# A change to a kernel

A Trainium2 kernel in raw Bass. Each change is traced through the code before it is run; then its result is given, and at the end why.

## The inputs

From the reference program:

~~~python
D_MODEL = 1024
BATCH = 1
SEQ = 256
DEPTH = 2
GRID_W = 64
CTX_LEN = 256
EPS = 1e-6
A_WIDTH = 512
A_CONV = 3
B_HEADS = 4
B_DK = 128
B_DV = 128
B_CONV = 3
B_CHUNK = 64
B_QK = B_HEADS * B_DK
B_VW = B_HEADS * B_DV
IN_EVEN = 3 * A_WIDTH + 2 * B_QK + 2 * B_VW + 4 * B_HEADS
MIX_EVEN = A_WIDTH + B_VW
C_HEADS = 8
C_Q_LORA = 384
C_KV_LORA = 256
C_NOPE = 128
C_ROPE = 64
C_VDIM = 128
C_QBLOCK = 128
IN_ODD = C_Q_LORA + C_KV_LORA + C_ROPE
MIX_ODD = C_HEADS * C_VDIM
ROPE_BASE = 10000.0
P_HEADS = 8
P_NKEYS = 128
P_NEXP = P_NKEYS * P_NKEYS
P_DKEY = 128
P_TOPK = 16
P_BLOCK = 128
N_EVEN = (DEPTH + 1) // 2
N_ODD = DEPTH // 2
kernel_name = 'hybrid_conv_deltanet_mla_peer_dit'
~~~

The reference program's inputs, by name, type and shape:

~~~text
x: float32 [1, 256, 1024]
c: float32 [1, 1024]
ctx: float32 [1, 256, 1024]
c_ctx: float32 [1024]
w_mod: float32 [2, 1024, 6144]
b_mod: float32 [2, 6144]
norm1: float32 [2, 1024]
norm2: float32 [2, 1024]
ev_w_in: float32 [1, 1024, 3600]
ev_a_conv: float32 [1, 3, 512]
ev_qkv_conv: float32 [1, 3, 1536]
ev_a_log: float32 [1, 2, 4]
ev_dt_bias: float32 [1, 2, 4]
ev_o_norm: float32 [1, 128]
ev_w_out: float32 [1, 1024, 1024]
od_w_in: float32 [1, 1024, 704]
od_q_norm: float32 [1, 384]
od_kv_norm: float32 [1, 256]
od_w_uq: float32 [1, 384, 1536]
od_w_ukv: float32 [1, 256, 2048]
od_w_out: float32 [1, 1024, 1024]
p_w_q: float32 [2, 1024, 1024]
p_keys: float32 [2, 8, 2, 128, 64]
p_u: float32 [2, 16384, 1024]
p_v: float32 [2, 16384, 1024]
norm_f: float32 [1024]
~~~

## The kernel

This version passes the check below. Parts that the changes do not touch are left out, as marked.

~~~python
from contextlib import ExitStack
import numpy as np
import concourse.bass as bass
from concourse import mybir
F32 = mybir.dt.float32
U32 = mybir.dt.uint32
ALU = mybir.AluOpType
ACT = mybir.ActivationFunctionType
AX = mybir.AxisListType.X
P = 128
D = 1024
KT = D // P
NTOK = 4
EPS = 1e-6
HB = 4
DK = 128
# ... lines 17 to 20 left out
PH = 8
NKEY = 128
TOPK = 16
GRID_W = 64
LEVELS = [1, 2, 4, 8, 16, 32, 64]
IDENT, ONES, LE, GT, GE, LT = range(6)
NCONST = 6
BLOCK_LEVELS = LEVELS[:-1]
NMASK = 2 * len(BLOCK_LEVELS) + 3
RING = 8
NSLOT = RING + 1
# ... lines 32 to 39 left out
        self.sem = sem
        self.events = list(events)
        self.at = {e: i + 1 for i, e in enumerate(self.events)}
        assert len(self.at) == len(self.events)
        self.done = 0
    def count(self, event):
        return self.at[event]
    def mark(self, ins, event):
        assert self.events[self.done] == event, (self.events[self.done], event)
        self.done += 1
        ins.then_inc(self.sem, 1)
class Steps:
    def __init__(self, eng, sem):
        self.eng, self.sem, self.n = eng, sem, 0
# ... lines 54 to 74 left out
def both_chunks(chunk, s):
    def later(q):
        yield from blank(SECOND_CHUNK)
# ... lines 78 to 84 stand in the diff
        yield y
        if y is not PART:
            n += 1
            if n % PACE == 0:
                yield
def beside(main, rest, part=lambda n: None):
    n = N_COLUMNS
    for i, _ in enumerate(y for y in main if y is not PART):
        for _ in range(2):
            for y in rest:
                if y is not PART:
                    break
        if i >= MODS_FROM and n < len(MODS):
            part(n)
            n += 1
    assert n == len(MODS)
# ... lines 101 to 129 left out
def mixer_groups(s, g):
    tiles = (2 * s, 2 * s + 1)
    def chunk(q):
# ... lines 133 to 145 left out
        for n in ("KS", "vT", "QS", "kT", "vnew", "intraV", "dS"):
            g.extend((n, q, d) for d in range(2))
# ... lines 148 to 158 stand in the diff
        for h in range(PH):
            g += [("q0", s, h)] + ([("s0", tiles[h % 2], h // 2 - 1)] if h >= 2 else [])
        g += [("s0", t, 3) for t in tiles]
# ... lines 162 to 171 left out
def part_stage(s):
    scores, outputs, turns = s // 3 if s % 3 == 0 else -1, (s - 6) // 3 if s % 3 == 0 else -1, -1
# ... lines 174 to 176 left out
def early_groups(g):
# ... lines 178 to 183 left out
    for s in range(PART_STAGES):
        scores, outputs, turns = part_stage(s)
# ... lines 186 to 197 left out
def late_groups(g):
# ... lines 199 to 203 left out
    g += [("out1", 3, 0), ("out1", 3, 1)] + pair(2, 2) + pair(2, 3)
# ... lines 205 to 212 stand in the diff
        whole(stages)
    beside(mixer_groups(0, first), rest_groups(0, first))
    for names in WOVEN:
# ... lines 216 to 221 left out
    late_groups(second)
# ... lines 223 to 228 stand in the diff
def whole(stages):
# ... lines 230 to 232 left out
    last = {3: ("pq", 0, 1), 4: ("pq", 0, 3), 5: ("pq", 0, 5), 1: ("ga", 0, 3), 2: ("ga", 0, 3),
            0: ("bg", 0, 1), 6: ("z", 1)}
# ... lines 235 to 248 left out
def build(nc, T, out):
    with ExitStack() as ctx:
        def sb(name, shape, dt=F32):
            return ctx.enter_context(nc.sbuf_tensor(name, shape, dt))
        def sem(name):
            return ctx.enter_context(nc.semaphore(name))
# ... lines 255 to 258 left out
        small = sb("small", [P, 1024])
        conv_w = sb("conv_w", [P, 16, 3])
        late = sb("late", [P, 1536])
        last_slot = sb("last_slot", [P, 2 * D])
# ... lines 263 to 282 left out
        ps = ctx.enter_context(nc.psum_tensor("ps", [P, 8, 512], F32))
        mods = nc.dram_tensor("mods", (2, 2, 6, D), F32, kind="Internal").ap()
        def const(i):
            return consts[:, i * P:(i + 1) * P]
# ... lines 287 to 290 left out
        def area(at, *shape, of=None):
            n = int(np.prod(shape))
            flat = arena if of is None else of
            assert at + n <= flat.shape[1]
            a = flat[:, at:at + n]
            if len(shape) == 1:
                return a
            names = "abcd"[:len(shape)]
            return a.rearrange(f"p ({' '.join(names)}) -> p {' '.join(names)}",
                               **{k: s for k, s in zip(names[:-1], shape)})
        mod_row = [straight[:, P * k:P * k + P] for k in range(ROWS)]
        norm_row = [diag[:, k, :] for k in range(ROWS)]
        hT = area(0, KT, 512)
# ... lines 304 to 340 left out
        S = area(27648, 2, 512)
        hx2 = area(24576, NTOK, D)
# ... lines 343 to 391 left out
        rstd = small[:, 104:128]
        alog = small[:, 128:136]
        dtb = small[:, 136:144]
        nexpa = small[:, 144:152]
        gdec = small[:, 152:184].rearrange("p (t c) -> p t c", t=NTOK)
        g1 = small[:, 184:216].rearrange("p (t c) -> p t c", t=NTOK)
        g2 = small[:, 216:248].rearrange("p (t c) -> p t c", t=NTOK)
# ... lines 399 to 404 stand in the diff
        def decay_to(d, t):
            at = 8 * d + 4 * (t % 2)
            return expo(t // 2)[:, at:at + 4]
        def decay_rest(d, t):
            at = 16 + 8 * d + 4 * (t % 2)
            return expo(t // 2)[:, at:at + 4]
        def decay_all(d, t):
            at = 32 + 8 * (t % 2) + 4 * d
# ... lines 413 to 428 left out
        product = Order(sem("product_done"), GROUPS)
# ... lines 430 to 438 left out
        row_landed = [sem(f"mod_bias_landed{i}") for i in range(ROWS)]
# ... lines 440 to 444 left out
        bc_landed = {n: sem("landed_" + "_".join(map(str, n))) for n in bc_names}
# ... lines 446 to 450 left out
        ssq_ready = Order(sem("ssq_ready"), norm_events)
        h_ready = Order(sem("h_ready"), norm_events)
        silu_c = sem("silu_c_ready")
        rows_ready = sem("mod_rows_ready")
        rows_zero = sem("mod_rows_zeroed")
# ... lines 456 to 461 stand in the diff
        gate_taken = Order(sem("gate_block_copied"), [(s, b) for s in range(2) for b in range(4)])
# ... lines 463 to 481 left out
        r_ready = Order(sem("r_ready"), pq)
# ... lines 483 to 488 stand in the diff
        lsq_ready = Order(sem("latent_square_ready"), LATENTS)
# ... lines 490 to 499 left out
        slot_landed = [sem(f"slot_landed{k}") for k in range(NSLOT)]
# ... lines 501 to 533 left out
        def out_bank(pe, name):
            bank, before = place_of[name]
            if before:
                pe.wait_ge(bank_free[bank], before)
            return ps[:, bank, :]
        def in_bank(eng, name):
            eng.wait_ge(product.sem, product.count(name))
            return ps[:, bank_of(name), :]
        def free_bank(ins, name):
            ins.then_inc(bank_free[bank_of(name)], 1)
        def taken(eng, name):
            bank, before = place_of[name]
            eng.wait_ge(bank_free[bank], before + 1)
        def sum_banks_taken(pe, count, banks=range(NBANK_SUMS, NBANK)):
# ... lines 548 to 552 left out
        for name, last, slot in LOADS:
# ... lines 554 to 558 left out
        def weights(eng, name):
            slot, use, _ = load_at[name]
            eng.wait_ge(w_landed[slot], 16 * use)
            return weight_slot(slot)
        def load_weight(sp, name, src):
            slot, _, before = load_at[name]
            if before is not None and before[0] == "mod":
                sp.wait_ge(mod_done, MODS.index(before[1:]) + 1)
            elif before is not None:
                sp.wait_ge(product.sem, product.count(before))
            sp.dma_start(weight_slot(slot), src).then_inc(w_landed[slot], 16)
# ... lines 570 to 572 left out
        def load_half(sp, i):
# ... lines 574 to 576 left out
            else:
                sp.wait_ge(product.sem, product.count((("out0", 1, 1), ("q0", 0, 3))[i // 2]))
# ... lines 579 to 616 left out
        def tok(t):
            return slice(t * P, (t + 1) * P)
# ... lines 619 to 624 left out
        def norm_act(act, stage, t, dst, first):
# ... lines 626 to 628 left out
            ssq_ready.mark(nc.scalar.activation(rstd[:, e:e + 1], ssq[:, e:e + 1], ACT.Sqrt, bias=eps_col,
                                                scale=1.0 / D), (stage, t))
        def norm_dve(dve, step, stage, t, dst, gain, shift):
            e = ssq_ready.count((stage, t)) - 1
            dve.wait_ge(ssq_ready.sem, e + 1)
# ... lines 634 to 640 left out
        def norm_pe(pe, stage, t, src):
            pe.wait_ge(h_ready.sem, h_ready.count((stage, t)))
            for half in range(2):
                name = ("ht", stage, t, half)
                bank = out_bank(pe, name)
                for j in range(4):
                    c = 4 * half + j
                    last = nc.tensor.transpose(bank[:, j * P:(j + 1) * P], src[:, c * P:(c + 1) * P], const(IDENT))
                product.mark(last, name)
        def norm_take(eng, copy, stage, t, half, slot, dst=None):
            bank = in_bank(eng, ("ht", stage, t, half))
            free_bank(copy((hT if dst is None else dst)[:, 4 * half:4 * half + 4, tok(slot)], bank.rearrange("p (k t) -> p k t", k=4)),
                      ("ht", stage, t, half))
        def norm_scale_dve(dve, t, dst, stage="m0"):
            e = ssq_ready.count((stage, t)) - 1
            dve.wait_ge(ssq_ready.sem, e + 1)
# ... lines 657 to 665 left out
        def modulated_dve(dve, s, t):
# ... lines 667 to 673 left out
            free_bank(last, ("ht", "m0", t, 1))
        def residual_half(dve, product_name, stage, t, c, gate, rows):
            cols = slice(512 * c, 512 * c + 512)
            bank = in_bank(dve, (product_name, t, c))
            free_bank(nc.vector.tensor_tensor(rows[:, c, :], bank, gate[:, cols], ALU.mult), (product_name, t, c))
            taken(dve, (product_name, t, c))
# ... lines 680 to 685 stand in the diff
                eng.wait_ge(rows_stored[m % 2], 32 * (m // 2 + 1))
        def mixer_dma(sp, s):
            m = MEM[s]
            last = 2 * s + 1
            if s == 1:
                sp.wait_ge(product.sem, product.count(("dS", 3, 1)))
                sp.wait_ge(s_ready.sem, s_ready.count((3, 1)))
# ... lines 693 to 707 stand in the diff
            sp.dma_start(m["keys"], T["keys"][0]).then_inc(bc_landed["keys0", s], 16)
        WEIGHT_STAGES = 5
        def mixer_act(act, s):
            A_, copy = nc.scalar.activation, nc.scalar.copy
            m = MEM[s]
            tiles = (2 * s, 2 * s + 1)
            def take_score(t, j):
                free_bank(copy(m["score"][:, t - 2 * s, 2 * j:2 * j + 2, :],
                               in_bank(act, ("s0", t, j)).rearrange("p (h n) -> p h n", h=2)), ("s0", t, j))
            def chunk(q):
# ... lines 718 to 737 left out
                free_bank(A_(P1s[:, 0:HB, :], over_blocks(in_bank(act, ("P1", q, lv)))[:, 0:HB, :], ACT.Copy,
                             scale=1.0), ("P1", q, lv))
                yield
                bank = over_blocks(in_bank(act, ("XBX", q, lv)))
                for d in range(2):
                    last = A_(corner(Xf, d, 1 - d)[:, HB * d:HB * d + HB, :], bank[rows_of(d), 0:HB, :], ACT.Copy,
                              scale=-1.0)
# ... lines 745 to 757 left out
            for i, t in enumerate(tiles):
                act_step(*[A_(m["osq"][:, i, h * P:(h + 1) * P], m["oacc"][:, i, h * P:(h + 1) * P],
                              ACT.Square, accum_out=ossq[:, 4 * t + h:4 * t + h + 1]) for h in range(HB)])
                osq_ready.mark(A_(orst[:, 4 * t:4 * t + 4], ossq[:, 4 * t:4 * t + 4], ACT.Sqrt, bias=eps_col,
                                  scale=1.0 / DK), t)
            yield
            yield
            def take_yb(t):
                free_bank(copy(m["yb"][:, :, tok(t - tiles[0])], heads(in_bank(act, ("ybT", t)))), ("ybT", t))
            if s == 0:
                yield
# ... lines 769 to 787 stand in the diff
                take_yb(t)
# ... lines 789 to 791 left out
            for i, t in enumerate(tiles):
                norm_act(act, "p0", t, m["hx2"][:, i, :], (x_ready.sem, x_ready.count(("m0", tiles[1]))))
# ... lines 794 to 807 left out
        def mixer_dve(dve, s):
# ... lines 809 to 819 left out
            def take_score(t, j):
                free_bank(V.tensor_copy(m["score"][:, t - 2 * s, 2 * j:2 * j + 2, :],
                                        in_bank(dve, ("s0", t, j)).rearrange("p (h n) -> p h n", h=2)), ("s0", t, j))
# ... lines 823 to 962 left out
            yield
# ... lines 964 to 984 stand in the diff
                yield
            dve.wait_ge(bc_landed["g0", s], 16)
            for t in tiles:
                for c in range(2):
                    yield
                    residual_half(dve, "out0", "m0", t, c, m["gate"], m["rows"])
                    yield
            dve.wait_ge(bc_landed["p0", s], 16)
# ... lines 993 to 998 left out
                norm_take(dve, V.tensor_copy, "p0", t, 1, i, m["hT"])
# ... lines 1000 to 1008 left out
        def accumulate(dst, pairs, first=True, last=True):
            for i, (l, r) in enumerate(pairs):
                ins = nc.tensor.matmul(dst, l, r, start=first and i == 0, stop=last and i == len(pairs) - 1)
            return ins
        def mixer_pe(pe, s):
            M, TR = nc.tensor.matmul, nc.tensor.transpose
# ... lines 1015 to 1033 left out
            def of(n, d):
# ... lines 1035 to 1037 left out
            def kT_(q, d):
                return lambda h: m["qkv"][:, 4 + h, tok(unit(q, d) - 2 * s)]
            def vT_(q, d):
                return lambda h: m["qkv"][:, 8 + h, tok(unit(q, d) - 2 * s)]
            def scores(t, j):
                pe.wait_ge(bc_landed["keys0", s], 16)
# ... lines 1044 to 1050 stand in the diff
            ident = lambda h: const(IDENT)
            def first_scores():
                w = [weights(pe, ("w_out0", s, c)).rearrange("p (k n) -> p k n", k=KT) for c in range(2)]
                pe.wait_ge(ya_ready, 2)
                def from_a(t, c):
                    accumulate(out_bank(pe, ("out0", t, c)), [(m["ya"][:, k, tok(t)], w[c][:, k, :]) for k in range(4)],
                               True, False)
                def from_b(t, c):
                    taken(pe, ("ybT", t))
                    product.mark(accumulate(ps[:, bank_of(("out0", t, c)), :],
                                            [(m["yb"][:, k, tok(t)], w[c][:, 4 + k, :]) for k in range(4)], False, True),
                                 ("out0", t, c))
# ... lines 1063 to 1065 left out
                def first_queries(t, name):
                    wq = weights(pe, ("w_q0", s, 0)).rearrange("p (k n) -> p k n", k=KT)
                    for half in range(2):
                        taken(pe, ("ht", "p0", t, half))
                    bank = out_bank(pe, name)
                    for h in range(2):
# ... lines 1072 to 1096 stand in the diff
                def xy_wait(n, lv):
                    pe.wait_ge(xy_ready[k].sem, xy_ready[k].count((n, q, lv)))
# ... lines 1099 to 1230 left out
        def first_query_of_head(pe, h):
            w = weights(pe, ("w_q0", 0, h // 4)).rearrange("p (k n) -> p k n", k=KT)
            product.mark(accumulate(out_bank(pe, ("q0", 0, h))[:, 0:256],
                                    [(w[:, k, (h % 4) * P:(h % 4 + 1) * P], MEM[0]["hT"][:, k, :]) for k in range(KT)]),
                         ("q0", 0, h))
        def woven_heads_pe(pe):
            m = MEM[0]
            for names in WOVEN:
                for name in names:
                    if name[0] == "q0":
                        first_query_of_head(pe, name[2])
                        continue
                    t, j = name[1:]
# ... lines 1244 to 1250 stand in the diff
                yield
        def woven_heads_act(act):
            copy, m = nc.scalar.copy, MEM[0]
            for names in WOVEN:
# ... lines 1255 to 1268 left out
        def qkv_pe(pe, s):
            M = nc.tensor.matmul
# ... lines 1271 to 1287 left out
            for j in range(6):
# ... lines 1289 to 1296 left out
                if j == 1:
# ... lines 1298 to 1301 left out
                    for n, masks in enumerate((SUM_TO, SUM_REST)):
                        for d in range(2):
                            at = 16 * n + 8 * d
# ... lines 1305 to 1316 left out
        def qkv_act(act, s):
            A_ = nc.scalar.activation
# ... lines 1319 to 1322 left out
            if s:
                act.wait_ge(product.sem, product.count(("q0", 0, 7)))
# ... lines 1325 to 1332 left out
            def softplus():
# ... lines 1334 to 1336 left out
                A_(beta[:, at, :], ab[:, at, 8:16], ACT.Sigmoid).then_inc(sp_act, 1)
                A_(g2[:, at, :], g2[:, at, :], ACT.Exp).then_inc(sp_act, 1)
                if s == 0:
                    A_(nexpa, alog, ACT.Exp).then_inc(sp_act, 1)
                act.wait_ge(sp_act, done + (2 if s else 3))
                A_(g2[:, at, :], g2[:, at, :], ACT.Ln, bias=1.0).then_inc(sp_act, 1)
# ... lines 1343 to 1435 left out
        def rest_pe(pe, s):
            h = MEM[s]["hT0"]
            for b in range(4):
                bank = out_bank(pe, ("ga", s, b))
                for i in range(2):
                    w = w_in_block(pe, s, 1 + i, b)
                    last = accumulate(bank[:, 256 * i:256 * i + 256], [(w[:, k, :], h[:, k, :]) for k in range(KT)])
                    if i == 0:
                        yield
                product.mark(last, ("ga", s, b))
                yield
            for j in range(2):
                bank = out_bank(pe, ("bg", s, j))
                for i in range(2):
                    w = w_in_block(pe, s, 0, 2 * j + i)
                    last = accumulate(bank[:, 256 * i:256 * i + 256], [(w[:, k, :], h[:, k, :]) for k in range(KT)])
                    if i == 0:
                        yield
                product.mark(last, ("bg", s, j))
                yield
            for i in range(2):
                t = 2 * s + i
                bank = out_bank(pe, ("z", t))
                for half in range(2):
                    if s == 0:
                        w = weights(pe, ("w_in", 6))[:, 2048 * half:2048 * half + 2048]
                    else:
                        w = half_weights(pe, 6, half)
                    w = w.rearrange("p (k n) -> p k n", k=4)
                    last = accumulate(bank, [(h[:, 4 * half + k, tok(i)], w[:, k, :]) for k in range(4)],
                                      half == 0, half == 1)
                    if half == 0:
                        yield
                product.mark(last, ("z", t))
                yield
# ... lines 1471 to 1537 left out
        def load_mod_rows(pool, n):
            i, c = MODS[n]
            cols = slice((c % 2) * 512, (c % 2) * 512 + 512)
            for s in range(2):
                pool.dma_start(mod_row[n % ROWS][s:P:32], quarters(T["b_mod"][i, c // 2, cols])).then_inc(
                    row_landed[n % ROWS], 16)
                if is_gain(n):
                    pool.dma_start(norm_row[n % ROWS][s:P:32], quarters(T["norms"][i, c // 6, cols])).then_inc(
                        row_landed[n % ROWS], 16)
        def mod_pe(pe, n):
            w = weights(pe, ("mod",) + MODS[n]).rearrange("p (k g n) -> p k g n", k=KT, g=4)
            if n >= 2:
                pe.wait_ge(mod_taken, n - 1)
                pe.wait_ge(column_taken, min(n - 1, N_COLUMNS))
            for k in range(KT):
                for g in range(4):
                    last = nc.tensor.matmul(ps[32 * g:32 * g + 2, 6 + n % 2, 0:P], sT[:, 2 * k:2 * k + 2],
                                            w[:, k, g, :], start=(k == 0), stop=(k == KT - 1))
            last.then_inc(mod_done, 1)
        def mod_dve(dve, n):
            V = nc.vector
            dve.wait_ge(row_landed[n % ROWS], 32 * sum(1 + is_gain(m) for m in range(n % ROWS, n + 1, ROWS)))
            dve.wait_ge(mod_done, n + 1)
            row = mod_row[n % ROWS]
            V.tensor_tensor(row, ps[:, 6 + n % 2, 0:P], row, ALU.add).then_inc(mod_taken, 1)
            dve.wait_ge(mod_taken, n + 1)
            if is_gain(n):
                dve_step(V.scalar_tensor_tensor(out=row, in0=row, scalar=1.0, in1=norm_row[n % ROWS], op0=ALU.add,
                                                op1=ALU.mult))
            dve.sem_inc(rows_ready, 1)
        def store_mod_rows(pool, n):
            i, c = MODS[n]
            for s in range(2):
                pool.dma_start(quarters(mods[i, s, c // 2, (c % 2) * 512:(c % 2) * 512 + 512]),
                               mod_row[n % ROWS][s:P:32]).then_inc(rows_stored[n % 2], 16)
        def column_pe(pe, n):
            pe.wait_ge(rows_ready, n + 1)
            nc.tensor.transpose(ps[:, 6 + n % 2, P:2 * P], mod_row[n], const(IDENT)).then_inc(column_done, 1)
        def column_dve(dve, n):
            dve.wait_ge(column_done, n + 1)
# ... lines 1578 to 1583 stand in the diff
        def first_block(block):
            @block.sync
            def _(sp):
# ... lines 1587 to 1593 left out
                sp.dma_start(small[:, 672:800], T["w_ab"]).then_inc(w_ab_landed, 16)
# ... lines 1595 to 1605 left out
            def _(pool):
# ... lines 1607 to 1609 left out
                pool.dma_start(const(IDENT), T["consts"][:, 0:P]).then_inc(ident_landed, 16)
# ... lines 1611 to 1618 left out
                nc.gpsimd.memset(straight[:, N_COLUMNS * P:ROWS * P], 0.0).then_inc(rows_zero, 1)
                nc.gpsimd.memset(diag[:, N_COLUMNS:ROWS, :], 0.0).then_inc(rows_zero, 1)
# ... lines 1621 to 1623 left out
                for n in range(len(MODS)):
                    pool.wait_ge(rows_ready, n + 1)
                    store_mod_rows(pool, n)
                    if n:
                        wait_stored(pool, n - 1) if n > 1 else pool.wait_ge(rows_stored[0], 32)
# ... lines 1629 to 1634 stand in the diff
            def _(act):
                act.wait_ge(c_landed, 16)
# ... lines 1637 to 1646 left out
            def _(dve):
                nc.vector.memset(ps[:, 6:8, 0:P], 0.0).then_inc(sums_zero, 1)
# ... lines 1649 to 1657 left out
                whole(qkv_dve(dve, 0))
                dve.sem_inc(slot_free, RING)
# ... lines 1660 to 1666 stand in the diff
                pe.wait_ge(sums_zero, 1)
                mod_pe(pe, 0)
                pe.wait_ge(ident_landed, 16)
                for t in range(2):
                    norm_pe(pe, "m0", t, hbuf0[0][:, t, :])
                for n in range(1, N_COLUMNS):
                    keep_busy(5, 3)
                    mod_pe(pe, n)
                    column_pe(pe, n - 1)
                keep_busy(5, 1)
# ... lines 1677 to 1683 stand in the diff
        TAIL_GROUPS = PAIRS[:SINGLES_FROM // GRP] + [(k,) for k in range(SINGLES_FROM, TOPK)]
        def ends_alone(G):
# ... lines 1686 to 1692 left out
        def straight_sum(T_):
            return ps[:, sum_bank(T_, 0, 0):sum_bank(T_, 0, 0) + 2, :]
        def crossed_sum(T_, i):
            return ps[rows_of(1 - i), sum_bank(T_, 1, 0):sum_bank(T_, 1, 0) + 2, :]
        def by_banks(rows):
            return rows.rearrange("p (a b) -> p a b", a=2)
# ... lines 1699 to 1713 stand in the diff
                        slot = (UNITS_SLOT, 0, 1, 2, 3, 4, 5, 6, RING)[(late - SHORT_HEADS * TOPK) % NSLOT]
                    yield (G, k), slot
                    n += 1
        RING_SLOT = dict(ring_order())
        SLOT_USE, SLOT_LAST, last_in = {}, {}, {}
        for n, (gk, slot) in enumerate(RING_SLOT.items()):
            uses_before, n_before = last_in.get(slot, (0, min(n, RING - 1) - RING))
            SLOT_USE[gk], SLOT_LAST[gk] = uses_before + 1, n_before
            last_in[slot] = (uses_before + 1, n)
# ... lines 1723 to 1728 stand in the diff
                pool.wait_ge(product.sem, product.count(("oT", HC // 2 - 1)))
            nc.gpsimd.indirect_dma_start(
                ring_slot(slot), None, table,
                bass.IndirectOffsetOnAxis(ap=expert_cur[:, par, k:k + 1], axis=0),
            ).then_inc(slot_landed[slot], 16)
# ... lines 1734 to 1738 left out
        def sums_act(act, G, par, j):
# ... lines 1740 to 1743 left out
            act_step(*[nc.scalar.activation(coef[:, par, k:k + 1], acts[:, par, k:k + 1], ACT.Copy,
                                            scale=gate_cur[:, par, k:k + 1])
                       for k in ks])
            act.wait_ge(slot_free, G * TOPK + ks[-1] + 1)
            for k in ks:
                nc.scalar.activation(diag[:, k % RING, :], const(IDENT), ACT.Copy,
                                     scale=coef[:, par, k:k + 1]).then_inc(diag_ready, 1)
        def gate_exp_act(act, G):
            act.wait_ge(gmax_ready, G + 1)
            nc.scalar.activation(gate_exp[:, :], best[:, :], ACT.Exp, bias=gate_stat[:, 0:1],
                                 accum_out=gate_stat[:, 1:2]).then_inc(gexp_ready, 1)
        def head_act(act, G, par, rank_next, between=lambda: None):
# ... lines 1756 to 1762 left out
        def tile_summed(eng, T_):
            eng.wait_ge(slot_free, (T_ + 1) * SLOTS + RING)
# ... lines 1765 to 1772 left out
        def tile_sum_dve(dve, T_, place):
            tile_summed(dve, T_)
            dve.wait_ge(peer_crossed, 2 * T_ + 2)
            if T_ == 0:
                dve.wait_ge(first_sums_kept, 1)
                nc.vector.tensor_tensor(place, place, straight[:, :], ALU.add).then_inc(peer_straight, 1)
            else:
                nc.vector.tensor_tensor(by_banks(place), by_banks(place), straight_sum(T_), ALU.add).then_inc(peer_straight, 1)
# ... lines 1781 to 1783 left out
        def crossed_residual_dve(dve, T_, t):
            dve.wait_ge(bc_landed[f"pg{T_ // 5}",], 16 if T_ == 5 else 32)
            dve.wait_ge(slot_free, (T_ + 1) * SLOTS - TOPK + SINGLES_FROM + RING)
# ... lines 1787 to 1820 left out
        def head_pe(pe, G, between=lambda: None):
            for j, ks in enumerate(groups_of(G)):
# ... lines 1823 to 1827 left out
                pe.wait_ge(diag_ready, G * TOPK + ks[-1] + 1)
# ... lines 1829 to 1889 left out
        RANK_FROM = 9
        RANK_EARLY = TOPK - RANK_FROM
        RANK_STEPS = 14
# ... lines 1893 to 1895 left out
        RANKS = [rank_dve(G, G % 2) for G in range(6 * PH)]
        def rank_steps(rank, first, last):
            for _ in range(first, last):
                next(rank)
        def head_dve(dve, G, place, rank_next, rank_after, between=lambda starts: None, sum_before=lambda: None):
            for k in range(TOPK):
                slot = RING_SLOT[G, k]
                dve.wait_ge(slot_landed[slot], SLOT_USE[G, k] * 16)
# ... lines 1904 to 1921 left out
        def heads_dve(dve, heads, between=lambda starts: None, at_head=lambda G: None):
            first, last = heads[0] // PH, heads[-1] // PH
            ranks = {G: RANKS[G] for G in heads}
            for G in heads:
                T_ = G // PH
                at_head(G)
                head_dve(dve, G, tile_place(T_), ranks.get(G + 1), ranks.get(G + 2), between,
# ... lines 1929 to 1931 left out
            crossed_residual_dve(dve, last, t)
# ... lines 1933 to 1941 stand in the diff
        def peer_residual_dve(dve, layer, t):
            place = tile_place(t + 2 * layer)
            gate = peer_gate1 if layer else peer_gate[:, t // 2, :]
            dve.wait_ge(bc_landed[f"pg{layer}",], 16 if layer else 32)
# ... lines 1946 to 1977 left out
        def turned_act(act, t):
            taken(act, ("mcol",))
            bank = in_bank(act, ("ht", "m1", t, 0))
            for k in range(4):
                last = nc.scalar.activation(hT1[:, k, :], bank[:, k * P:(k + 1) * P], ACT.Identity,
                                            bias=mod_columns1[:, t // 2, 0, k:k + 1],
                                            scale=mod_columns1[:, t // 2, 1, k:k + 1])
# ... lines 1985 to 2046 left out
        def turn_latent_pe(pe, name, t):
            TR = nc.tensor.transpose
            source = {"ckvT": "lkv", "cqT": "lq"}[name]
            pe.wait_ge(lat_ready.sem, lat_ready.count((source, t)))
# ... lines 2051 to 2083 left out
        def early_pe(pe, tiles):
            sums_copied(pe, max(tiles))
            for t in tiles:
                if t == 0:
                    pe.wait_ge(bc_landed["m1",], 32)
# ... lines 2089 to 2108 left out
        def early_act(act, tiles):
            copy = nc.scalar.copy
            for t in tiles:
                if t == 0:
                    free_bank(copy(small[:, 800:832], in_bank(act, ("mcol",))[:, 0:32]), ("mcol",))
                norm_act(act, "m1", t, xn[t], (x_ready.sem, x_ready.count(("p0", max(t, 1)))))
# ... lines 2115 to 2133 left out
        def early_dve(dve, tiles):
            dve.wait_ge(bc_landed["lat",], 48)
# ... lines 2136 to 2154 left out
        SC = float(NOPE + ROPE) ** -0.5
# ... lines 2156 to 2281 left out
        def sums_and_mixer(block):
            table = T["experts0"]
            @block.sync
            def _(sp):
# ... lines 2286 to 2288 left out
                sp.wait_ge(product.sem, product.count(("s0", 3, 3)))
# ... lines 2290 to 2397 left out
                pool.wait_ge(x_ready.sem, x_ready.count(("p0", 3)))
# ... lines 2399 to 2805 left out
    turned = [(c // s == r // s + 1) & (r // s % 2 == 0) for s in BLOCK_LEVELS]
# ... lines 2807 to 2832 left out
    keys = np.zeros((2, P, PH, 2, NKEY), np.float32)
# ... lines 2834 to 2855 left out
    feed, T = {}, {}
    for name, v in arrays.items():
        feed[f"in_{name}"] = np.ascontiguousarray(v)
        T[name] = nc.dram_tensor(f"in_{name}", v.shape, F32, kind="ExternalInput").ap()
# ... lines 2860 to 2863 left out
~~~

## The check

Each version is built for the chip and then run in the instruction-level simulator with its race detector on. The run must end, and the outputs must be finite and agree with the reference within bounds. A version can fail by a data race, a semaphore race, a deadlock, NaN or inf, wrong values, a read of memory that it has not written, or a refusal by the build. The simulator fills memory that was never written with NaN and refuses most reads of bytes that still belong to an earlier tile.

## Change 1, to the kernel above

~~~diff
--- before.py
+++ after.py
@@ -78,7 +78,7 @@
         yield from chunk(q)
     both = together(chunk(2 * s), later(2 * s + 1))
     return paced(both) if s else both
-PACE = 4
+PACE = 6
 def paced(stages):
     n = 0
     for y in stages:
@@ -148,11 +148,9 @@
             yield
     yield from both_chunks(chunk, s)
     if s == 0:
-        g += [("ybT", 0), ("out0", 0, 0), ("out0", 0, 1), ("ybT", 1), ("out0", 1, 0)]
-        g += [("ht", "p0", 0, h) for h in range(2)] + [("out0", 1, 1), ("q0a",)]
-        g += [("ht", "p0", 1, h) for h in range(2)] + [("s0", 0, 0), ("q0b",), ("q0", 0, 2)]
-        for h in range(3, WOVEN_FROM):
-            g += [("q0", 0, h), ("s0", h % 2, (h - 2) // 2)]
+        g += [("ybT", 0), ("out0", 0, 0), ("out0", 0, 1), ("xT", 0), ("shift_q",), ("xT", 1), ("q0a",)]
+        g += [("shift_s",), ("s0", 0, 0), ("ybT", 1), ("out0", 1, 0), ("out0", 1, 1)]
+        g += [("ht", "p0", t, h) for t in range(2) for h in range(2)] + [("q0b",), ("q0", 0, 2)]
     else:
         g += [("ybT", t) for t in tiles] + [("out0", t, c) for t in tiles for c in range(2)]
         g += [("ht", "p0", t, h) for t in tiles for h in range(2)]
@@ -205,8 +203,8 @@
     g += [("ht", "p1", 3, h) for h in range(2)]
     for j in range(4):
         g += pair(3, j)
-WOVEN_FROM = 6
-WOVEN = [[("q0", 0, 6)], [("q0", 0, 7), ("s0", 0, 2)], [("s0", 1, 2), ("s0", 0, 3)], [("s0", 1, 3)]]
+WOVEN = [[("q0", 0, 3)], [("q0", 0, 4), ("s0", 0, 1)], [("q0", 0, 5), ("s0", 1, 0)], [("q0", 0, 6), ("s0", 1, 1)],
+         [("q0", 0, 7), ("s0", 0, 2)], [("s0", 1, 2), ("s0", 0, 3)], [("s0", 1, 3)]]
 def group_names():
     first = [("ht", "m0", t, h) for t in (0, 1) for h in range(2)]
     for stages in (qkv_groups(0, first),):
@@ -223,6 +221,7 @@
     return first + second
 MODS = [(i, c) for i in range(2) for c in range(12)]
 N_COLUMNS = 4
+COLUMNS_P0 = range(6, 10)
 ROWS = 8
 MODS_FROM = 8
 W_IN_ORDER = (3, 4, 5, 1, 2, 0, 6)
@@ -399,6 +398,9 @@
         beta = small[:, 248:280].rearrange("p (t c) -> p t c", t=NTOK)
         mod_columns = small[:, 640:672].rearrange("p (v k s) -> p v k s", v=2, k=KT)
         w_ab = small[:, 672:800].rearrange("p (k n) -> p k n", k=KT)
+        mod_columns_p0 = small[:, 912:944].rearrange("p (v k s) -> p v k s", v=2, k=KT)
+        raw_xT, raw_qT = area(0, KT, P, of=late), area(1024, 2, P, of=late)
+        shift_q, shift_s = area(1280, 2, P, of=late), area(0, 512, of=last_slot)
         mod_columns1 = small[:, 800:832].rearrange("p (s v k) -> p s v k", s=2, v=2)
         def expo(s):
             return small[:, 280 + 48 * s:328 + 48 * s]
@@ -456,6 +458,8 @@
         sums_zero = sem("mod_sums_zeroed")
         column_done = sem("mod_column_turned")
         column_taken = sem("mod_column_taken")
+        p0_column_done = sem("p0_column_turned")
+        p0_column_taken = sem("p0_column_taken")
         xa_conv = Order(sem("xa_scaled"), [(s, b) for s in range(2) for b in range(4)])
         conv_ready = Order(sem("conv_ready"), [(s, j) for s in range(2) for j in range(6)])
         centre_ready = Order(sem("centre_tap_ready"), [(s, j) for s in range(2) for j in range(6)])
@@ -483,6 +487,7 @@
         s_ready = Order(sem("state_ready"), ["zero"] + pq)
         osq_ready = Order(sem("o_square_ready"), list(range(NTOK)))
         yb_ready = Order(sem("y_b_ready"), list(range(NTOK)))
+        x_half_ready = sem("x_first_half_ready")
         x_ready = Order(sem("x_ready"), [("m0", t) for t in range(NTOK)] + [("p0", t) for t in range(NTOK)]
                         + [("m1", t) for t in (2, 3)] + [("p1", t) for t in (2, 3)])
         LATENTS = [("lkv", 0), ("lkv", 1), ("lkv", 2), ("lq", 2), ("lkv", 3), ("lq", 3)]
@@ -680,6 +685,8 @@
             last = nc.vector.tensor_tensor(x[:, t, cols], x[:, t, cols], rows[:, c, :], ALU.add)
             if c:
                 x_ready.mark(last, (stage, t))
+            elif (stage, t) == ("m0", 0):
+                last.then_inc(x_half_ready, 1)
         act_step, dve_step = Steps(nc.scalar, act_steps), Steps(nc.vector, dve_steps)
         def wait_stored(eng, n):
             for m in (n - 1, n):
@@ -693,15 +700,18 @@
                 sp.wait_ge(osq_ready.sem, osq_ready.count(3))
             for c in range(2):
                 load_weight(sp, ("w_out0", s, c), T["ev_w_out"][c])
+            if s == 0:
+                for c in range(2):
+                    load_weight(sp, ("w_q0", s, c), T["w_q0"][c])
             wait_stored(sp, 5)
             sp.dma_start(m["gate"], mods[0, s, 2].partition_broadcast(P)).then_inc(bc_landed["g0", s], 16)
             if s == 0:
                 sp.wait_ge(osq_ready.sem, osq_ready.count(1))
             wait_stored(sp, 9)
             sp.dma_start(m["modbc"], mods[0, s, 3:5].partition_broadcast(P)).then_inc(bc_landed["p0", s], 16)
-            for c in range(2):
-                load_weight(sp, ("w_q0", s, c), T["w_q0"][c])
             if s == 1:
+                for c in range(2):
+                    load_weight(sp, ("w_q0", s, c), T["w_q0"][c])
                 sp.wait_ge(h_ready.sem, h_ready.count(("p0", last)))
             else:
                 sp.wait_ge(osq_ready.sem, osq_ready.count(1))
@@ -769,19 +779,24 @@
                 norm = lambda t: norm_act(act, "p0", t, m["hx2"][:, t, :], (x_ready.sem, x_ready.count(("m0", t))))
                 two_heads = lambda name: in_bank(act, name)[:, 0:256].rearrange("p (h n) -> p h n", h=2)
                 take_yb(0)
+                act.wait_ge(p0_column_taken, len(COLUMNS_P0))
+                bank = in_bank(act, ("xT", 0))
+                for k in range(4):
+                    last = A_(raw_xT[:, k, :], bank[:, k * P:(k + 1) * P], ACT.Copy, scale=mod_columns_p0[:, 1, k, 0:1])
+                free_bank(last, ("xT", 0))
+                shifts = in_bank(act, ("shift_q",))[:, 0:2]
+                free_bank(copy(shift_q, shifts.unsqueeze(2).broadcast_to((P, 2, P))), ("shift_q",))
                 norm(0)
+                free_bank(copy(raw_qT, two_heads(("q0a",))), ("q0a",))
+                free_bank(copy(shift_s, in_bank(act, ("shift_s",))), ("shift_s",))
                 take_yb(1)
-                norm_take(act, copy, "p0", 0, 0, 0, m["hT"])
+                gate_exp_act(act, 0)
                 norm(1)
-                free_bank(copy(m["qT"][:, 0:2, tok(0)], two_heads(("q0a",))), ("q0a",))
-                for half in range(2):
-                    norm_take(act, copy, "p0", 1, half, 1, m["hT"])
+                for t in range(2):
+                    for half in range(2):
+                        norm_take(act, copy, "p0", t, half, t, m["hT"])
                 free_bank(copy(m["qT"][:, 0:2, tok(1)], two_heads(("q0b",))), ("q0b",))
-                gate_exp_act(act, 0)
-                for h in range(2, WOVEN_FROM):
-                    free_bank(copy(m["qT"][:, h, :], in_bank(act, ("q0", s, h))[:, 0:256]), ("q0", s, h))
-                    if h > 2:
-                        take_score(h % 2, (h - 2) // 2)
+                free_bank(copy(m["qT"][:, 2, :], in_bank(act, ("q0", s, 2))[:, 0:256]), ("q0", s, 2))
                 yield
                 return
             for t in tiles:
@@ -964,21 +979,33 @@
             yield
             if s == 0:
                 dve.wait_ge(bc_landed["g0", s], 16)
-                dve.wait_ge(bc_landed["p0", s], 16)
                 def residual(t, c):
                     residual_half(dve, "out0", "m0", t, c, m["gate"], m["rows"])
                 def norm(t):
+                    dve.wait_ge(bc_landed["p0", s], 16)
                     norm_dve(dve, step, "p0", t, m["hx2"][:, t, :], m["modbc"][:, 1, :], m["modbc"][:, 0, :])
                 residual(0, 0)
                 residual(0, 1)
+                dve.wait_ge(p0_column_taken, len(COLUMNS_P0))
+                bank = in_bank(dve, ("xT", 1))
+                for j in range(4):
+                    last = V.tensor_scalar(raw_xT[:, 4 + j, :], bank[:, j * P:(j + 1) * P],
+                                           mod_columns_p0[:, 1, 4 + j, 0:1], None, ALU.mult)
+                free_bank(last, ("xT", 1))
                 norm(0)
+                e = ssq_ready.count(("p0", 0)) - 1
+                bank = in_bank(dve, ("s0", 0, 0))
+                taken(dve, ("shift_s",))
+                free_bank(V.scalar_tensor_tensor(out=m["score"][:, 0, 0:2, :], in0=bank.rearrange("p (h n) -> p h n", h=2),
+                                                 scalar=rstd[:, e:e + 1],
+                                                 in1=shift_s.rearrange("p (h n) -> p h n", h=2), op0=ALU.mult, op1=ALU.add),
+                          ("s0", 0, 0))
+                taken(dve, ("s0", 0, 0))
+                rank_steps(RANKS[0], 0, RANK_STEPS)
                 residual(1, 0)
-                norm_take(dve, V.tensor_copy, "p0", 0, 1, 0, m["hT"])
+                rank_steps(RANKS[1], 0, RANK_EARLY)
                 residual(1, 1)
                 norm(1)
-                take_score(0, 0)
-                taken(dve, ("s0", 0, 0))
-                first_ranks_dve(RANKS[0:2])
                 yield
                 return
             for _ in range(WEIGHT_STAGES):
@@ -1044,7 +1071,7 @@
                 bank = out_bank(pe, ("s0", t, j))
                 for k in range(2):
                     h = 2 * j + k
-                    taken(pe, ("q0", s, h) if s or h >= 2 else ("q0a",) if t == 0 else ("q0b",))
+                    taken(pe, ("q0", s, h))
                     last = M(bank[:, 256 * k:256 * k + 256], m["qT"][:, h, tok(t - 2 * s)], m["keys"][:, h, :],
                              start=True, stop=True)
                 product.mark(last, ("s0", t, j))
@@ -1072,25 +1099,58 @@
                         last = accumulate(bank[:, h * P:(h + 1) * P], [(wq[:, k, h * P:(h + 1) * P], m["hT"][:, k, tok(t)])
                                                                        for k in range(KT)])
                     product.mark(last, name)
+                def turn_x(half):
+                    if half:
+                        pe.wait_ge(x_ready.sem, x_ready.count(("m0", 0)))
+                    else:
+                        pe.wait_ge(x_half_ready, 1)
+                    bank = out_bank(pe, ("xT", half))
+                    for j in range(4):
+                        c = (4 * half + j) * P
+                        last = TR(bank[:, j * P:(j + 1) * P], x[:, 0, c:c + P], const(IDENT))
+                    product.mark(last, ("xT", half))
+                wq = lambda: weights(pe, ("w_q0", s, 0)).rearrange("p (k n) -> p k n", k=KT)
                 from_a(0, 0)
                 from_a(0, 1)
                 turn_b(0)
-                from_a(1, 0)
                 from_b(0, 0)
                 from_b(0, 1)
-                from_a(1, 1)
+                turn_x(0)
+                pe.wait_ge(p0_column_taken, len(COLUMNS_P0))
+                w_q = wq()
+                bank = out_bank(pe, ("shift_q",))
+                for h in range(2):
+                    last = accumulate(bank[:, h:h + 1], [(w_q[:, k, h * P:(h + 1) * P], mod_columns_p0[:, 0, k, 0:1])
+                                                         for k in range(KT)])
+                product.mark(last, ("shift_q",))
+                turn_x(1)
+                bank = out_bank(pe, ("q0a",))
+                for half in range(2):
+                    taken(pe, ("xT", half))
+                    for h in range(2):
+                        for k in range(4 * half, 4 * half + 4):
+                            last = M(bank[:, h * P:(h + 1) * P], w_q[:, k, h * P:(h + 1) * P], raw_xT[:, k, :],
+                                     start=h == 0 and k == 0, stop=k == KT - 1, skip_group_check=True)
+                product.mark(last, ("q0a",))
+                taken(pe, ("shift_q",))
+                pe.wait_ge(bc_landed["keys0", s], 16)
+                for name, source in ((("shift_s",), shift_q), (("s0", 0, 0), raw_qT)):
+                    if source is raw_qT:
+                        taken(pe, ("q0a",))
+                    bank = out_bank(pe, name)
+                    for h in range(2):
+                        last = M(bank[:, 256 * h:256 * h + 256], source[:, h, :], m["keys"][:, h, :], start=True, stop=True)
+                    product.mark(last, name)
                 turn_b(1)
-                from_b(1, 0)
-                norm_pe(pe, "p0", 0, m["hx2"][:, 0, :])
-                from_b(1, 1)
-                first_queries(0, ("q0a",))
-                norm_pe(pe, "p0", 1, m["hx2"][:, 1, :])
-                scores(0, 0)
+                for c in range(2):
+                    from_a(1, c)
+                    from_b(1, c)
+                for t in range(2):
+                    norm_pe(pe, "p0", t, m["hx2"][:, t, :])
+                for half in range(2):
+                    taken(pe, ("ht", "p0", 0, half))
                 first_queries(1, ("q0b",))
-                for h in range(2, WOVEN_FROM):
-                    first_query_of_head(pe, h)
-                    if h >= 3:
-                        scores(h % 2, (h - 2) // 2)
+                first_query_of_head(pe, 2)
             def chunk(q):
                 k = q % 2
                 X, Y, A, P1s, Bm, Aoff, Xf, R = (m[n][k] for n in ("X", "Y", "A", "P1s", "Bm", "Aoff", "Xf", "R"))
@@ -1244,7 +1304,7 @@
                     bank = out_bank(pe, name)
                     for k in range(2):
                         h = 2 * j + k
-                        taken(pe, ("q0", 0, h))
+                        taken(pe, ("q0", 0, h) if h >= 2 else ("q0b",))
                         last = nc.tensor.matmul(bank[:, 256 * k:256 * k + 256], m["qT"][:, h, tok(t)], m["keys"][:, h, :],
                                                 start=True, stop=True)
                     product.mark(last, name)
@@ -1578,6 +1638,22 @@
             turned = ps[:, 6 + n % 2, P:2 * P].rearrange("p (g r) -> p g r", g=4)[:, :, 0:2]
             at = 4 * (n % 2)
             nc.vector.tensor_copy(mod_columns[:, n // 2, at:at + 4, :], turned).then_inc(column_taken, 1)
+        def later_mod_pe(pe, n):
+            mod_pe(pe, n)
+            if n - 1 in COLUMNS_P0:
+                pe.wait_ge(rows_ready, n)
+                if n - 3 in COLUMNS_P0:
+                    pe.wait_ge(p0_column_taken, n - 2 - COLUMNS_P0[0])
+                nc.tensor.transpose(ps[:, 6 + (n - 1) % 2, P:2 * P], mod_row[(n - 1) % ROWS], const(IDENT)).then_inc(
+                    p0_column_done, 1)
+        def later_mod_dve(dve, n):
+            mod_dve(dve, n)
+            if n - 1 in COLUMNS_P0:
+                i = n - 1 - COLUMNS_P0[0]
+                dve.wait_ge(p0_column_done, i + 1)
+                turned = ps[:, 6 + (n - 1) % 2, P:2 * P].rearrange("p (g r) -> p g r", g=4)[:, :, 0:2]
+                at = 4 * (i % 2)
+                nc.vector.tensor_copy(mod_columns_p0[:, i // 2, at:at + 4, :], turned).then_inc(p0_column_taken, 1)
         def keep_busy(bank, n):
             for _ in range(n):
                 nc.tensor.matmul(ps[:, bank, :], const(IDENT), x[:, 0, 0:512], start=True, stop=True)
@@ -1629,6 +1705,8 @@
                     if n and n + ROWS - 1 < len(MODS):
                         if n <= N_COLUMNS:
                             pool.wait_ge(column_done, n)
+                        if n - 1 in COLUMNS_P0:
+                            pool.wait_ge(p0_column_done, n - COLUMNS_P0[0])
                         load_mod_rows(pool, n + ROWS - 1)
                 wait_stored(pool, len(MODS) - 1)
             @block.scalar
@@ -1660,7 +1738,7 @@
                 dve_step(nc.vector.memset(S[:, :, :], 0.0))
                 dve.sem_inc(s_ready.sem, 1)
                 s_ready.done += 1
-                beside(mixer_dve(dve, 0), rest_dve(dve, 0), lambda n: mod_dve(dve, n))
+                beside(mixer_dve(dve, 0), rest_dve(dve, 0), lambda n: later_mod_dve(dve, n))
             @block.tensor
             def _(pe):
                 pe.wait_ge(silu_c, 1)
@@ -1677,7 +1755,7 @@
                 column_pe(pe, N_COLUMNS - 1)
                 keep_busy(5, 3)
                 whole(qkv_pe(pe, 0))
-                beside(mixer_pe(pe, 0), rest_pe(pe, 0), lambda n: mod_pe(pe, n))
+                beside(mixer_pe(pe, 0), rest_pe(pe, 0), lambda n: later_mod_pe(pe, n))
         PAIRS = [(k, k + 1) for k in range(0, TOPK, GRP)]
         LAST_TILES = (3, 5)
         SINGLES_FROM = 14
@@ -1699,15 +1777,16 @@
         KEYS_SLOT = 12288 // (2 * D)
         UNITS_SLOT = 14336 // (2 * D)
         SHORT_HEADS = 2
+        FREE_SLOTS = 5
         def ring_order():
             n = 0
             for G in range(6 * PH):
                 for k in range(TOPK):
                     late = n - 4 * PH * TOPK
                     if n < TOPK:
-                        slot = (0, 1, 2, 3, 4, 5, 7, RING)[n % (NSLOT - 1)]
+                        slot = (1, 2, 3, 5, RING, 0, 4, 7)[n % (NSLOT - 1)]
                     elif late < 0:
-                        slot = (KEYS_SLOT, 0, 1, 2, 3, 4, 5, 7, RING)[(n - TOPK) % NSLOT]
+                        slot = (KEYS_SLOT, 1, 2, 3, 5, RING, 0, 4, 7)[(n - TOPK) % NSLOT]
                     elif late < SHORT_HEADS * TOPK:
                         slot = (0, 1, 2, 3, 4, 5, 6, RING)[late % (NSLOT - 1)]
                     else:
@@ -1723,6 +1802,8 @@
         def sums_pool(pool, G, par, k, table):
             slot = RING_SLOT[G, k]
             pool.wait_ge(slot_free, SLOT_LAST[G, k] + 1 + RING)
+            if G == 0 and k == FREE_SLOTS:
+                pool.wait_ge(h_ready.sem, h_ready.count(("p0", 1)))
             if G == 1 and k == 0:
                 pool.wait_ge(product.sem, product.count(("s0", 1, 3)))
             if G == 4 * PH + SHORT_HEADS and k == 0:
@@ -1933,9 +2014,6 @@
             straight_residual_dve(dve, last, t)
         def tile_place(T_):
             return hx2[:, T_, :] if T_ < NTOK else hx2_1[T_ - 2]
-        def first_ranks_dve(ranks):
-            rank_steps(ranks[0], 0, RANK_STEPS)
-            rank_steps(ranks[1], 0, RANK_EARLY)
         def peer_gate_dma(sp):
             for s in range(2):
                 sp.dma_start(peer_gate[:, s, :], mods[0, s, 5].partition_broadcast(P)).then_inc(bc_landed["pg0",], 16)
~~~

### Trace

1. Hunks in order.
   - `PACE` 4 to 6 changes the yields of the second mixer.
   - `mixer_groups` for s=0 is reordered and gains xT, shift_q and shift_s. `WOVEN` takes heads 3 to 5 and three more scores.
   - `COLUMNS_P0` = 6..9.
   - New areas: small[912:944], late[0:1536], last_slot[0:512].
   - New semaphores: p0_column_done, p0_column_taken, x_half_ready. The residual increments the last one.
   - SP moves the w_q0 loads earlier.
   - ACT, DVE and PE bodies of the first scores are rewritten.
   - `scores` and the woven scores change their taken names.
   - `later_mod_pe/dve` transpose rows through PSUM banks 6/7; Pool waits before row reuse.
   - The ring order changes, `FREE_SLOTS` = 5, and `first_ranks_dve` is removed.

2. Product order. The list gives ybT0, out0 00, out0 01, xT0, shift_q, xT1, q0a, shift_s, s0 00, ybT1, out0 10, out0 11, four ht, q0b, q0 2. PE marks: turn_b(0), from_b twice, turn_x(0), shift_q, turn_x(1), q0a, shift_s, s0, turn_b(1), from_b(1,0), from_b(1,1), norm_pe twice, q0b, head 2. The orders agree, so the assert in `mark` holds.

3. Does a bank or semaphore cycle arise? The bank map is left out; a six-bank rotation serves as a trial. q0a would reuse ybT0's bank (ACT frees it first), shift_s that of out0 00, s0 that of out0 01 (DVE residuals first), ybT1 that of xT0. ACT frees xT0 and shift_q before norm(0), while DVE frees xT1 before it waits for ssq. ACT then takes q0a, shift_s, ybT1 and waits for gmax. DVE has s0 00 by then, because the ACT copies that PE needs for it, q0a and shift_q, come first. Residual(1,0) follows the ranks, and PE's out0 10 needs nothing from them. No cycle appears under that trial map.

4. Values. MODS 6,7 are c=6,7, vector 3 (shift). MODS 8,9 are vector 4, changed by `is_gain` to (1+scale)*norm. For n=7, i=0 gives v=0, at=0; for n=10, i=3 gives v=1, at=4. The columns 32g+s select quarter g and s. raw_xT is x times gain, raw_qT its query, and the score is rstd*raw + shift score. rstd is indexed by token on the output partitions. This matches the normalised and shifted query.

5. q0a accumulation: first matmul h=0,k=0 has start; h=1,k=0 does not. By the Trainium skill, page "PSUM — Partial Sum Buffer", the first clears the bank's bits and a later write where the bit is clear overwrites. Columns 0:128 and 128:256 are disjoint, and half 1 adds k=4..7. For shift_q, h=1's start clears bits only; column 0 is already complete. Both sums are sound.

6. Space and first writers. raw_xT is 1024, raw_qT 256, shift_q 256: late is filled to exactly 1536. shift_s is 512 of 2048. ACT writes raw_xT's low half and DVE its high half; PE waits `taken(("xT", half))` for each. raw_qT, shift_q and shift_s all have taken waits before use. The earlier users of late and small[912:944] are left out.

7. Row reuse. At Pool n=7, p0_column_done ≥ 1 precedes the load of row 14%8=6. At n=10 it waits 4 before row 17%8=1. PE transposes only after `rows_ready ≥ n`, which DVE raises after its add and gain step. These accesses are ordered.

8. Is the PSUM bank shared with the column copy safe? `later_mod_pe(7)` writes column 6 into bank 6, columns 128:256. DVE copies it at the end of `later_mod_dve(7)`. Then `later_mod_pe(8)` starts with `mod_pe(8)`, writing bank 6, columns 0:128. Its waits on DVE are mod_taken ≥ 7, raised by mod 6's add, and column_taken ≥ 4, from the old columns. Neither covers p0_column_taken ≥ 1. The new wait comes after `mod_pe` and covers column n-3: at n=9 it waits 1. The Trainium skill's PSUM page says a TensorE write and a VectorE read on one bank and quadrant collide even on disjoint columns.

9. Does something else order it? Between `part(7)` and `part(8)` both engines run a mixer stage, and PE may wait there on DVE work issued after the column copy. In-order DVE completion would then close the gap. The chunk code (`xy_wait` and its producers) is mostly left out. The same question holds for columns 7, 8, 9 against mods 9, 10, 11. No printed wait names it; whether a stage wait covers all four cannot be settled here.

10. Ring. G=0, k=0..4 use slots 1,2,3,5,RING; k=5 waits h_ready(p0,1), behind the second tile's residual. RING holds shift_s, whose only reader is DVE's first score, before `rank_steps(RANKS[0])`. The gather needs the ranks, so that reuse is ordered. Slots 1,2,3,5 equal arena 2048:8192 and 10240:12288; MEM is left out, so their tenants are not shown. The uses-before numbers still follow the tuple, since SLOT_USE and SLOT_LAST are computed from the order itself.

11. SP: w_q0 moves ahead of wait_stored(5), and its slot waits stay in `load_weight`. The relative order of w_out0 and w_q0 is kept. The woven score for heads 0,1 is tile 1, whose query is q0b, so the replaced name is right. `scores` is left to s=1, where q0 names exist.

12. Weighing. The handshakes, arithmetic and row reuse close. The riskiest new access is `mod_pe(8)` into bank 6 beside DVE's column copy; the direct wait is missing, and only the stage waits between two parts can order it. Those exist for every stage of a chunk pipeline in likelihood, but are not printed. If the version fails, a bank conflict there, or a gather into a slot still in use, is met first. The forecast is a narrow pass.

Verdict before the run: it passes the check (chance of passing: 56 in 100).

### Result

The version failed with a data race.

~~~text
PsumBankConflict: PSUM bank conflict (core 0): PE WRITE(ps) and the earlier DVE READ(ps) both use PSUM bank 6, partitions 0-31, and nothing orders them: the earlier instruction is DVE instruction #140 and engine PE is only synchronized with DVE instructions through #133.
Prior Instruction I-895 : DVE TensorCopy wait:S[p0_column_turned]>=1 out=[dt.float32@small_set+912:[[1024, 128], [1, 8]]] in=[dt.float32@ps_set+3200:[[4096, 128], [32, 4], [1, 2]]]  update:S[p0_column_taken]++1
Current Instruction I-2230 :  PE Matmult wait:S[mod_column_taken]>=4 out=[dt.float32@ps_set+3072:[[4096, 2], [1, 128]]] in=[dt.float32@arena_set+20480:[[28672, 128], [1, 128]], dt.float32@small_set:[[1024, 128], [1, 2]]] start_tensor_calc=True stop_tensor_calc=False tile_size=(128, 32) tile_position=(0, 0) 
~~~

## Trying a fix

Step 8 found this fault: I-895, DVE instruction #140, copies column 6 to `small` offset 912 from bank 6; I-2230 is the first matmul of `mod_pe(8)`, synchronized only through #133. The wait must precede `mod_pe` and count column n-2, hence n-7.

~~~diff
--- before.py
+++ after.py
@@ -1640,9 +1640,9 @@
             nc.vector.tensor_copy(mod_columns[:, n // 2, at:at + 4, :], turned).then_inc(column_taken, 1)
         def later_mod_pe(pe, n):
+            if n - 2 in COLUMNS_P0:
+                pe.wait_ge(p0_column_taken, n - 1 - COLUMNS_P0[0])
             mod_pe(pe, n)
             if n - 1 in COLUMNS_P0:
                 pe.wait_ge(rows_ready, n)
-                if n - 3 in COLUMNS_P0:
-                    pe.wait_ge(p0_column_taken, n - 2 - COLUMNS_P0[0])
                 nc.tensor.transpose(ps[:, 6 + (n - 1) % 2, P:2 * P], mod_row[(n - 1) % ROWS], const(IDENT)).then_inc(
                     p0_column_done, 1)
~~~

For n = 8 to 11 PE now waits for counts 1 to 4, so each copy ends before its bank is written again. The removed wait counted one column fewer and is implied. DVE's copy needs only the transpose of the preceding part, so no cycle arises. The left-out bank map and the tenants of `late`, the small columns and the ring slots may still hide a second fault; a pass is somewhat likelier than not. Chance of passing: 64 in 100.

The patched version passed the check.

The pass confirms the diagnosis in the simulator with its race detector; the patched version was not run on a chip. The patch cures the fault. For n = 8 to 11 it gives up the overlap of `mod_pe(n)` with the earlier copy, and also with `mod_dve(dve, n - 1)`, which stands before that copy in DVE's order. The wait could also stand beside `column_taken` in `mod_pe`. "DVE's copy needs only the transpose" is too narrow: `mod_dve(dve, n)` comes first, with its waits on `row_landed` and `mod_done`.

## Why change 1 failed

The deciding rule stands on the Trainium skill's PSUM page: TensorE and VectorE may not access one bank and quadrant at once, even at disjoint columns. Such an overlap raises an error and mostly corrupts the read, so a run on a chip could return wrong values when the two meet. Before the change, the printed code of the mods read banks 6 and 7 only in the early column copies, all covered by the clamped `column_taken` wait, and in the adds, covered by `mod_taken`.

The trace in hindsight. Step 8 found the exact pair and the missing wait. The error is in step 12: stage waits "exist for every stage of a chunk pipeline in likelihood". Step 9 had just said "No printed wait names it", so the forecast of a pass rested on an order nobody had shown. The sentence "The handshakes, arithmetic and row reuse close" in step 12 is false too: the handshake between the column copy and `mod_pe` was open, as step 8 had shown.

The printed code argued the other way. For the early columns `mod_pe` carries its own bank guard: `column_taken` asks for 1 at n=2 and 3 at n=4, covering the copy from the same bank. The clamp at `N_COLUMNS` was enough while only columns 0 to 3 existed. The change adds four copies outside that count, and places each after the add of its column's mod, so even a `mod_taken` that counts that add does not cover the copy.

The second suspicion, a gather into a slot still in use, concerns lines that the patch leaves alone. The patched version passed with them, so the simulator found no such fault.

To carry over. When a change adds an access by one engine to a PSUM bank and quadrant that another engine rewrites each turn, check that some wait of the writer before its first write there can be met only after the new access has ended. The wait may count that access itself or later work that is ordered behind it. A clamped old semaphore, or one raised before the new access, does not cover it.
